# A change to a kernel

A Trainium2 kernel in Tile. Each change is traced through the code before it is run; then its result is given, and at the end why.

## The inputs

From the reference program:

~~~python
D_MODEL = 1024
BATCH = 1
SEQ = 1024
DEPTH = 2
N_META = 16
EPS = 1e-6
SSD_D_INNER = 2 * D_MODEL
SSD_HEAD_DIM = 64
SSD_HEADS = SSD_D_INNER // SSD_HEAD_DIM
SSD_GROUPS = 8
SSD_HPG = SSD_HEADS // SSD_GROUPS
SSD_STATE = 128
SSD_CONV = 4
SSD_CHUNK = 128
SSD_CONV_DIM = SSD_D_INNER + 2 * SSD_GROUPS * SSD_STATE
SSD_IN_DIM = SSD_D_INNER + SSD_CONV_DIM + SSD_HEADS
MLA_HEADS = 16
MLA_NOPE = 64
MLA_ROPE = 32
MLA_V = 64
MLA_QK = MLA_NOPE + MLA_ROPE
MLA_Q_RANK = 384
MLA_KV_RANK = 256
MLA_IN_DIM = MLA_Q_RANK + MLA_KV_RANK + MLA_ROPE
ROPE_THETA = 10000.0
ATTN_BLOCK = 128
D_FF = 4 * D_MODEL
N_SSD_LAYERS = (DEPTH + 1) // 2
N_MLA_LAYERS = DEPTH // 2
kernel_name = "hybrid_ssd_mla_meta_trunk"
_drawn_inputs = setup_inputs
def setup_inputs(seed: int = 0) -> dict:
    key = jax.random.key(seed)
    ks = jax.random.split(key, 24)
    f32 = jnp.float32
    def nrm(k, shape, fan_in):
        return jax.random.normal(k, shape, f32) * (fan_in ** -0.5)
    def gain(k, shape):
        return 1.0 + 0.02 * jax.random.normal(k, shape, f32)
    ns, nm = N_SSD_LAYERS, N_MLA_LAYERS
    dt0 = jnp.exp(jax.random.uniform(ks[7], (ns, SSD_HEADS), f32, np.log(1e-3), np.log(1e-1)))
    return {
        "x": jax.random.normal(ks[0], (BATCH, SEQ, D_MODEL), f32),
        "meta_tokens": jax.random.normal(ks[1], (N_META, D_MODEL), f32),
        "ln_mix": gain(ks[2], (DEPTH, D_MODEL)),
        "ln_mlp": gain(ks[3], (DEPTH, D_MODEL)),
        "ssd_w_in": nrm(ks[4], (ns, D_MODEL, SSD_IN_DIM), D_MODEL),
        "ssd_conv_w": nrm(ks[5], (ns, SSD_CONV, SSD_CONV_DIM), SSD_CONV),
        "ssd_conv_b": 0.02 * jax.random.normal(ks[6], (ns, SSD_CONV_DIM), f32),
        "ssd_dt_bias": dt0 + jnp.log(-jnp.expm1(-dt0)),
        "ssd_a_log": jnp.log(jax.random.uniform(ks[8], (ns, SSD_HEADS), f32, 1.0, 16.0)),
        "ssd_d": 1.0 + 0.1 * jax.random.normal(ks[9], (ns, SSD_HEADS), f32),
        "ssd_norm": gain(ks[10], (ns, SSD_D_INNER)),
        "ssd_w_out": nrm(ks[11], (ns, SSD_D_INNER, D_MODEL), SSD_D_INNER),
        "mla_w_in": nrm(ks[12], (nm, D_MODEL, MLA_IN_DIM), D_MODEL),
        "mla_q_a_norm": gain(ks[13], (nm, MLA_Q_RANK)),
        "mla_w_q_b": nrm(ks[14], (nm, MLA_Q_RANK, MLA_HEADS * MLA_QK), MLA_Q_RANK),
        "mla_kv_a_norm": gain(ks[15], (nm, MLA_KV_RANK)),
        "mla_w_kv_b": nrm(ks[16], (nm, MLA_KV_RANK, MLA_HEADS * (MLA_NOPE + MLA_V)), MLA_KV_RANK),
        "mla_q_norm": gain(ks[17], (nm, MLA_QK)),
        "mla_k_norm": gain(ks[18], (nm, MLA_QK)),
        "mla_w_out": nrm(ks[19], (nm, MLA_HEADS * MLA_V, D_MODEL), MLA_HEADS * MLA_V),
        "mlp_w_up": nrm(ks[20], (DEPTH, D_MODEL, D_FF), D_MODEL),
        "mlp_w_down": nrm(ks[21], (DEPTH, D_FF, D_MODEL), D_FF),
    }
def setup_inputs(seed=0):
    import zlib
    import numpy as np
    out = dict(_drawn_inputs(seed))
    spreads = {}
    factors = {'ln_mlp': 2.932,
     'ssd_norm': 3.664,
     'mla_q_a_norm': 8.0,
     'mla_kv_a_norm': 8.0,
     'mla_q_norm': 8.0,
     'mla_k_norm': 8.0}
    for name, (base, spread) in spreads.items():
        noise = np.random.default_rng([zlib.crc32(name.encode()), seed]).standard_normal(out[name].shape)
        drawn = base * np.exp(spread * noise) if base else spread * noise
        out[name] = __import__('jax').numpy.asarray(drawn.astype(out[name].dtype))
    for name, factor in factors.items():
        out[name] = (out[name] * factor).astype(out[name].dtype)
    return out
~~~

## The kernel

This version passes the check below. Parts that the changes do not touch are left out, as marked.

~~~python
import numpy as np
from contextlib import ExitStack
import concourse.bass as bass
import concourse.tile as tile
from concourse import mybir
from concourse.masks import make_identity
from concourse._compat import with_exitstack
F32 = mybir.dt.float32
F32R = mybir.dt.float32r
BF16 = mybir.dt.bfloat16
AF = mybir.ActivationFunctionType
ALU = mybir.AluOpType
AX = mybir.AxisListType
PSUM = bass.MemoryType.PSUM
DRAM = bass.MemoryType.DRAM
P = 128
D = 1024
KD = D // P
SEQ = 1024
META = 16
T = SEQ + META
# ... lines 22 to 27 stand in the diff
HPG = 4
HEADS = 32
CONVD = 4096
DFF = 4096
AH = 16
NOPE, ROPE, VD, QK = 64, 32, 64, 96
QR, KVR = 384, 256
NEG = -1.0e30
@with_exitstack
def trunk(ctx: ExitStack, tc, x, meta, ln_mix, ln_mlp, w_in, conv_w, conv_b, dt_bias, a_log, d_skip,
          ssd_norm, w_out, m_in, q_a_g, w_qb, kv_a_g, w_kvb, q_g, k_g, m_out, w_up, w_down,
          rope, out, dbg=None):
    nc = tc.nc
    V, S, G, PE = nc.vector, nc.scalar, nc.gpsimd, nc.tensor
    const = ctx.enter_context(tc.tile_pool(reuse_waits="tile", name="const", bufs=1))
    dram = ctx.enter_context(tc.tile_pool(reuse_waits="tile", name="dram", bufs=1, space=DRAM))
    right = ExitStack()
    actp = right.enter_context(tc.tile_pool(reuse_waits="tile", name="acts", bufs=1, side="right"))
    hn = actp.tile([P, KD, 2, T], F32R, name="hn")
    def x_rows(i):
        return meta if i == 0 else x[0, (i - 1) * P:i * P, :]
    xin_stack = ExitStack()
    xin = xin_stack.enter_context(tc.tile_pool(reuse_waits="tile", name="xin", bufs=4, side="right"))
    def x_load(i):
        xt = xin.tile([P, D], F32, name="xt")
        nc.sync.dma_start(xt[:CHUNKS[i][1], :], x_rows(i))
        return xt
    x_tiles = [x_load(i) for i in range(2)]
    g0 = xin.tile([P, D], F32, name="g0", bufs=1)
    nc.sync.dma_start(g0, ln_mix[0].partition_broadcast(P))
    x_tiles += [x_load(i) for i in range(2, 4)]
    ident = const.tile([P, P], F32, name="ident")
    make_identity(nc, ident)
    ones = const.tile([P, P], F32, name="ones")
    V.memset(ones, 1.0)
    tri = const.tile([P, P], F32, name="tri")
    G.affine_select(out=tri, in_=ones, compare_op=ALU.is_ge, fill=0.0, base=0,
                    pattern=[[1, P]], channel_multiplier=-1)
    mhalf = const.tile([P, 32], F32, name="mhalf")
    V.memset(mhalf, -0.5)
# ... lines 68 to 70 left out
    with tc.tile_pool(reuse_waits="tile", name="prows", bufs=1) as pr, \
            tc.tile_pool(reuse_waits="tile", name="prps", bufs=1, space=PSUM) as prps:
        rows = pr.tile([P, P], F32, name="rows")
        V.memset(rows, 0.0)
        for r0, src in ((R_MIX, ln_mix.rearrange("d (k p) -> (d k) p", p=P)),
# ... lines 76 to 80 left out
            nc.sync.dma_start(rows[r0:r0 + src.shape[0], :], src)
# ... lines 82 to 84 left out
        PE.transpose(tpp[:, 0, :], rows, ident)
        PE.transpose(tpp[:, 1, :], crow, ident)
        V.tensor_copy(prm, tpp[:, 0, :])
        V.tensor_scalar(cw, tpp[:, 1, :], 0.5, None, ALU.mult)
        V.tensor_scalar(prm[:, R_CB:R_CB + 32], prm[:, R_CB:R_CB + 32], 0.5, None, ALU.mult)
    def split_into(hi, lo, src, eng_hi, eng_lo):
        if eng_hi is S:
            S.copy(hi, src)
        else:
            eng_hi.tensor_copy(hi, src)
        eng_lo.tensor_tensor(lo, src, hi.bitcast(F32), ALU.subtract)
    def mm3(ps, pairs):
        n = len(pairs)
        for i, (whi, wlo, xhi, xlo) in enumerate(pairs):
            PE.matmul(ps, whi, xhi, start=i == 0, stop=False)
            PE.matmul(ps, whi, xlo, start=False, stop=False)
# ... lines 101 to 107 stand in the diff
        kt, m = src.shape[0] // P, src.shape[1]
        n = kt * m
        raw = wraw_pool.tile([P, WE], F32, name="wraw")
        nc.sync.dma_start(raw[:, :n].rearrange("p (k m) -> p k m", k=kt), src.rearrange("(k p) m -> p k m", p=P))
        hl = whl_pool.tile([P, 2, WE], F32R, name="whl")
        split_into(hl[:, 0, :n], hl[:, 1, :n], raw[:, :n], S, G)
        return [hl[:, i, :n].rearrange("p (k m) -> p k m", k=kt) for i in range(2)]
    def gain_split(h, row0, acts, sq_sum, pool, pieces):
        for k in range(KD):
            gn = prm[:, row0 + k:row0 + k + 1]
            for t0, n in pieces:
                ts = slice(t0, t0 + n)
                S.activation(acts[k][:, 0, ts], h[:, k, ts], AF.Copy, scale=gn)
                V.scalar_tensor_tensor(acts[k][:, 1, ts], h[:, k, ts], gn, acts[k][:, 0, ts].bitcast(F32),
                                       ALU.mult, ALU.subtract)
            for i, (t0, n) in enumerate(pieces):
                ts = slice(t0, t0 + n)
                if k == 0:
                    S.activation(sq_sum[:, ts], h[:, k, ts], AF.Square)
                else:
                    sq = pool.tile([P, 512], F32, name="sqk")[:, :n]
                    S.activation(sq, h[:, k, ts], AF.Square)
                    (V if k == KD - 1 or i == 0 else G).tensor_tensor(sq_sum[:, ts], sq_sum[:, ts], sq, ALU.add)
# ... lines 131 to 136 left out
    ssd = ExitStack()
    psm = ssd.enter_context(tc.tile_pool(reuse_waits="tile", name="psm", bufs=3, space=PSUM))
    psa = ssd.enter_context(tc.tile_pool(reuse_waits="tile", name="psa", bufs=2, space=PSUM))
    sp = ssd.enter_context(tc.tile_pool(reuse_waits="tile", name="sp", bufs=1))
    spb = ssd.enter_context(tc.tile_pool(reuse_waits="tile", name="spb", bufs=2))
    def proj_part(w, m, t0, n, evac):
        ps = psm.tile([P, 512], F32, name="psm")
# ... lines 144 to 148 left out
        for t0, n in THIRDS:
            proj_part(w, m, t0, n, evac)
    def x_chunk(i):
        c0, n = CHUNKS[i]
# ... lines 153 to 155 left out
        junk = xin.tile([P, D], F32, name="junk", bufs=1)
# ... lines 157 to 213 left out
    with tc.tile_pool(reuse_waits="tile", name="dtp", bufs=1) as dp:
# ... lines 215 to 231 left out
        done = 0
        for t0, n in THIRDS:
            if t0 == 0:
                for i in range(3):
                    x_chunk(i)
                done = 3
# ... lines 238 to 246 left out
        S.activation(e, e, AF.Exp, scale=-1.0)
# ... lines 248 to 269 left out
        for src, dst in ((v, dtk), (acs, ack)):
            ps = psa.tile([P, 9, HEADS], F32, name="tp")
# ... lines 272 to 283 left out
    spa = ssd.enter_context(tc.tile_pool(reuse_waits="tile", name="spa", bufs=2))
    def ssd_core(g, xT, bT, cT, zs):
        h0 = HPG * g
        gsq = spa.tile([P, T], F32, name="gsq")
        st = None
        for c, (c0, n) in enumerate(CHUNKS):
# ... lines 290 to 293 left out
            tp = psa.tile([P, 512], F32, name="tp")
# ... lines 295 to 341 left out
            sq = spa.tile([P, 2, P], F32, name="sq")
            S.activation(sq[:, :, :n], yc[:, :, :n], AF.Square)
            G.tensor_tensor(gsq[:, cs], sq[:, 0, :n], sq[:, 1, :n], ALU.add)
            yield
        srow = spa.tile([1, T], F32, name="srow", bufs=1)
        for t0, n in THIRDS:
            ps = psm.tile([P, 512], F32, name="psm")
            PE.matmul(ps[0:1, :n], ones[:, 0:1], gsq[:, t0:t0 + n], start=True, stop=True)
            S.copy(srow[:, t0:t0 + n], ps[0:1, :n])
# ... lines 351 to 353 left out
        V.tensor_scalar(gr, gr, 1.0 / 256.0, 4.0 * EPS, ALU.mult, ALU.add)
        G.tensor_tensor(gr, gr, mhalf[:TR, :TC], ALU.pow)
# ... lines 356 to 358 left out
    for g in range(GROUPS - 1):
        core = ssd_core(g, *cur)
        done = [0, 0]
        def between():
            done[0] += 1
            while done[1] * 6 < done[0] * 10:
                done[1] += 1
                next(core, None)
        cur = (*in_proj_bcx(g + 1, between), in_proj_z(g + 1, spa, between))
    right.close()
    right = ExitStack()
    hres = right.enter_context(tc.tile_pool(reuse_waits="tile", name="hres", bufs=1, side="right"))
    h = hres.tile([P, KD, T], F32, name="h")
    def out_cols(psp, name, acts, wsrc, m0, mn, pieces, first=False):
        whi, wlo = load_w(wsrc)
        for m in range(mn):
            ms = slice(m * P, (m + 1) * P)
            for t0, n in pieces:
                ts = slice(t0, t0 + n)
                ps = psp.tile([P, 512], F32, name=name)
                mm3(ps[:, :n], [(whi[:, k, ms], wlo[:, k, ms], a[:, 0, ts], a[:, 1, ts]) for k, a in enumerate(acts)])
                if first:
# ... lines 381 to 386 stand in the diff
        rb = spa.tile([P, T], F32, name="gsq")
        nc.sync.dma_start(rb, grs_d[g, :].partition_broadcast(P))
        raw = spa.tile([P, 2, T], F32, name="zs") if g % 2 == 0 else spb.tile([P, 2, T], F32, name="xT")
        nc.sync.dma_start(raw, gscr[g * 256:(g + 1) * 256, :].rearrange("(j p) t -> p j t", p=P))
        acts = []
        for j in range(2):
            k = 2 * g + j
            a = oap.tile([P, 2, T], F32R, name="oact")
            for t0, n in THIRDS:
                ts = slice(t0, t0 + n)
                V.scalar_tensor_tensor(raw[:, j, ts], raw[:, j, ts], prm[:, R_SN + k:R_SN + k + 1], rb[:, ts],
                                       ALU.mult, ALU.mult)
                split_into(a[:, 0, ts], a[:, 1, ts], raw[:, j, ts], S, G)
            acts.append(a)
# ... lines 401 to 407 stand in the diff
            xt = spb.tile([P, 3 + T], F32, name="pre")[:, :D]
            nc.sync.dma_start(xt[:n, :], x_rows(i))
            for b in range(2):
                ps = psm.tile([P, 4, P], F32, name="psm")
                for j in range(4):
                    PE.transpose(ps[:, j, :n], xt[:n, (4 * b + j) * P:(4 * b + j + 1) * P], ident[:n, :n])
                hs = h[:, 4 * b:4 * b + 4, c0:c0 + n]
                V.tensor_tensor(hs, hs, ps[:, :, :n], ALU.add)
            yield
    acts0 = ssd_acts(0)
    core = ssd_core(GROUPS - 1, *cur)
    outs = ssd_out(0, acts0, True)
    acts = ssd_acts(1)
    for i, _ in enumerate(core):
        if i in (1, 3):
            next(outs)
        if i == 4:
            outs = ssd_out(1, acts)
        if i in (5, 7):
            next(outs)
    res = residual()
    for g in range(2, GROUPS):
        for _ in ssd_out(g, ssd_acts(g)):
            next(res, None)
    for _ in res:
        pass
    ssd.close()
    oap_stack.close()
    if dbg == "ssd":
        for k in range(KD):
            nc.sync.dma_start(out[0, :, :].rearrange("t (k p) -> p k t", p=P)[:, k, :], h[:, k, META:])
        right.close()
        return
    def mlp(h, layer, pieces, tail=None):
        FC = 256
        with ExitStack() as st:
            ap_ = st.enter_context(tc.tile_pool(reuse_waits="tile", name="mact", bufs=KD))
            xs = [ap_.tile([P, 2, T], F32R, name="mx") for _ in range(KD)]
            one = st.enter_context(tc.tile_pool(reuse_waits="tile", name="mone", bufs=1))
            rb = one.tile([P, T], F32, name="rb")
            tp = st.enter_context(tc.tile_pool(reuse_waits="tile", name="mtmp", bufs=4))
            hp = st.enter_context(tc.tile_pool(reuse_waits="tile", name="mhid", bufs=4))
            pd = st.enter_context(tc.tile_pool(reuse_waits="tile", name="mpd", bufs=4, space=PSUM))
            pu = st.enter_context(tc.tile_pool(reuse_waits="tile", name="mpu", bufs=4, space=PSUM))
# ... lines 452 to 468 left out
            def up(c):
                hid = []
                for m in range(FC // P):
                    whi, wlo = load_w(w_up[layer, :, c * FC + m * P:c * FC + (m + 1) * P])
                    a = hp.tile([P, 2, T], F32R, name="hid")
                    for t0, n in pieces:
# ... lines 475 to 481 left out
                        split_into(a[:, 0, ts], a[:, 1, ts], r, S, G)
                    hid.append(a)
                return hid
            def down(c, hid, order):
                for m0 in (0, 4):
                    whi, wlo = load_w(w_down[layer, c * FC:(c + 1) * FC, m0 * P:(m0 + 4) * P])
                    for m, (t0, n) in order:
                        ms = slice(m * P, (m + 1) * P)
                        ts = slice(t0, t0 + n)
# ... lines 491 to 493 left out
                        V.tensor_tensor(h[:, m0 + m, ts], h[:, m0 + m, ts], ps[:, :n], ALU.add)
# ... lines 495 to 497 left out
            for c in range(nch):
                cur = up(c)
                if prev is not None:
                    down(c - 1, prev, order)
                prev = cur
            if tail is None:
                down(nch - 1, prev, order)
            else:
                tail(lambda p: down(nch - 1, prev, [(m, p) for m in range(KD)]), pieces)
    mlp(h, 0, THIRDS)
    if dbg == "mlp0":
        for k in range(KD):
            nc.sync.dma_start(out[0, :, :].rearrange("t (k p) -> p k t", p=P)[:, k, :], h[:, k, META:])
        right.close()
        return
    oscr = dram.tile([D, T], F32, name="oscr")
    hspill2 = dram.tile([P, KD, T], F32, name="hspill2")
    sums_d = dram.tile([AH, SEQ], F32, name="sums_d")
    rec_d = dram.tile([AH, SEQ], F32, name="rec_d")
    NQ = SEQ // P
# ... lines 518 to 524 stand in the diff
    tabs = lat_stack.enter_context(tc.tile_pool(reuse_waits="tile", name="tabs", bufs=1))
    cos2 = tabs.tile([P, 9, ROPE], F32, name="cos2")
    sin2 = tabs.tile([P, 9, ROPE], F32, name="sin2")
    qg = tabs.tile([P, QK], F32, name="qg")
    kg = tabs.tile([P, QK], F32, name="kg")
    idb = cst.tile([P, P], BF16, name="idb")
    maskb = cst.tile([P, 2 * P], BF16, name="maskb")
    maskq = cst.tile([P, P], F32, name="maskq")
    V.tensor_copy(idb, ident)
    nc.sync.dma_start(qg, q_g.partition_broadcast(P).rearrange("p o d -> p (o d)"))
    nc.sync.dma_start(kg, k_g.partition_broadcast(P).rearrange("p o d -> p (o d)"))
    gcol = cst.tile([QK, 2], F32, name="gcol")
    V.memset(gcol, 1.0)
    nc.sync.dma_start(gcol[:NOPE, 0:1], q_g.rearrange("o d -> d o")[:NOPE, :])
    nc.sync.dma_start(gcol[:NOPE, 1:2], k_g.rearrange("o d -> d o")[:NOPE, :])
# ... lines 540 to 561 stand in the diff
        V.tensor_copy(maskb[:, P:], mk)
        G.affine_select(out=maskq, in_=ng, compare_op=ALU.is_gt, fill=0.0, base=0,
                        pattern=[[1, P]], channel_multiplier=-1)
    with ExitStack() as st:
        sm = st.enter_context(tc.tile_pool(reuse_waits="tile", name="asm", bufs=1))
        sqp = st.enter_context(tc.tile_pool(reuse_waits="tile", name="asq", bufs=3))
        pt = st.enter_context(tc.tile_pool(reuse_waits="tile", name="apt", bufs=1, space=PSUM))
        pp = st.enter_context(tc.tile_pool(reuse_waits="tile", name="aps", bufs=4, space=PSUM))
        hsq = sm.tile([P, T], F32, name="hsq")
        sq = [sm.tile([P, T], F32, name=f"asq{i}") for i in range(2)]
        kpT = sm.tile([ROPE, T], F32, name="kpT")
        ap_ = st.enter_context(tc.tile_pool(reuse_waits="tile", name="aact", bufs=KD))
        xs = [ap_.tile([P, 2, T], F32R, name="ax") for _ in range(KD)]
        gain_split(h, R_MIX + KD, xs, hsq, sqp, THIRDS)
# ... lines 576 to 582 stand in the diff
        for m in range(6):
            mw = P if m < 5 else ROPE
            whi, wlo = load_w(m_in[0, :, m * P:m * P + mw])
            for t0, n in THIRDS:
                ts = slice(t0, t0 + n)
                ps = pp.tile([P, 512], F32, name="aps")
                mm3(ps[:mw, :n], [(whi[:, k, :], wlo[:, k, :], xs[k][:, 0, ts], xs[k][:, 1, ts])
                                  for k in range(KD)])
                if m == 5:
                    V.tensor_copy(kpT[:, ts], ps[:ROPE, :n])
                    continue
                if m in (0, 3):
                    S.activation(sq[m // 3][:, ts], ps[:, :n], AF.Square)
                else:
                    sqt = sqp.tile([P, 512], F32, name="sqk")[:, :n]
                    S.activation(sqt, ps[:, :n], AF.Square)
                    G.tensor_tensor(sq[m // 3][:, ts], sq[m // 3][:, ts], sqt, ALU.add)
                dst = qlat[m] if m < 3 else kvlat[m - 3]
                gn = prm[:, R_QA + m:R_QA + m + 1]
                S.activation(dst[:, 0, ts], ps[:, :n], AF.Copy, scale=gn)
# ... lines 603 to 627 stand in the diff
            k2 = sm.tile([P, 9, ROPE], F32, name=f"k2{w_}")[pr_, cs_, :]
            V.tensor_tensor(kr, pe[pr_, cs_, :], bc(rh, nn, ROPE), ALU.mult)
            V.tensor_tensor(k2, kr, kr, ALU.mult)
            V.tensor_reduce(sp_, k2, AX.X, ALU.add)
            V.tensor_scalar(sp_, sp_, 1.0 / QK, EPS, ALU.mult, ALU.add)
            V.tensor_tensor(ek[pr_, cs_], sp_, msk, ALU.mult)
            V.tensor_tensor(kr, kr, kg[pr_, NOPE:].unsqueeze(1).to_broadcast([nn, w_, ROPE]), ALU.mult)
            V.tensor_tensor(kpe[pr_, cs_, :], kr, cos2[pr_, cs_, :], ALU.mult)
            V.tensor_tensor(k2[:, :, 0:hd], kr[:, :, hd:], sin2[pr_, cs_, 0:hd], ALU.mult)
            V.tensor_tensor(k2[:, :, hd:], kr[:, :, 0:hd], sin2[pr_, cs_, hd:], ALU.mult)
# ... lines 638 to 643 stand in the diff
    qTl = [hb.tile([P, SEQ], F32R, name=f"qTl{i}") for i in range(NB)]
    kTh = [hb.tile([P, T], F32R, name=f"kTh{i}") for i in range(NB)]
    kTl = [hb.tile([P, T], F32R, name=f"kTl{i}") for i in range(NB)]
    NV, VW = 3, VD + 2
    vh = [hb.tile([P, 9, 2, VW], F32R, name=f"vh{i}") for i in range(NV)]
    vl = [hb.tile([P, 9, 2, VD], F32R, name=f"vl{i}") for i in range(NV)]
    for i in range(NB):
        G.memset(kTh[i][QK:QK + 1, :].bitcast(F32), 1.0)
    for i in range(NV):
        G.memset(vh[i][:, :, :, VD:].bitcast(F32), 1.0)
    sml = att.enter_context(tc.tile_pool(reuse_waits="tile", name="asml", bufs=2))
    ptl = att.enter_context(tc.tile_pool(reuse_waits="tile", name="aptl", bufs=3))
    fin = att.enter_context(tc.tile_pool(reuse_waits="tile", name="afin", bufs=2))
    pst = att.enter_context(tc.tile_pool(reuse_waits="tile", name="pst", bufs=2, space=PSUM))
    ppv = att.enter_context(tc.tile_pool(reuse_waits="tile", name="ppv", bufs=1, space=PSUM))
    ppj = att.enter_context(tc.tile_pool(reuse_waits="tile", name="ppj", bufs=5, space=PSUM))
    kq_tiles = {}
    def proj_tok(ps, lat, w, c0, n):
        k_n = len(lat)
        for i in range(k_n):
            xh, xl = lat[i][:, 0, c0:c0 + n], lat[i][:, 1, c0:c0 + n]
            PE.matmul(ps, xh, w[0][:, i, :], start=i == 0, stop=False)
            PE.matmul(ps, xh, w[1][:, i, :], start=False, stop=False)
            PE.matmul(ps, xl, w[0][:, i, :], start=False, stop=i == k_n - 1)
    def prep_kv(p):
        wkv = load_w(w_kvb[0, :, p * 256:(p + 1) * 256])
# ... lines 670 to 683 stand in the diff
            for i, c in enumerate(grp):
                vdh, vdl = vhp[:n, c, :, :VD], vlp[:n, c, :, :]
# ... lines 686 to 693 stand in the diff
            G.tensor_tensor(kq, kq, mhalf[pr_, 0:2 * w_].rearrange("p (c j) -> p c j", j=2), ALU.pow)
# ... lines 695 to 751 stand in the diff
            np_ = -(-nk // 512)
            step = 2 * (-(-nk // (2 * np_)))
            mx = sml.tile([P, 4], F32, name="mx", bufs=4)
            for b in range(np_):
                k0 = b * step
                n = min(step, nk - k0)
                ps = ppj.tile([P, 512], F32, name="ppj")
                last = b == np_ - 1
# ... lines 760 to 801 stand in the diff
                S.activation(pf[:n, :w_], ps[:n, :w_], AF.Exp, scale=float(QK) ** -0.5)
                (S.copy if c % 2 else V.tensor_copy)(ph[:n, :w_], pf[:n, :w_])
# ... lines 804 to 810 stand in the diff
        rc = fin.tile([P, NQ], F32, name="rc")
        nc.sync.dma_start(rc, sums_d[hh, :].rearrange("(p i) -> p i", i=NQ))
        V.reciprocal(rc, rc)
# ... lines 814 to 862 stand in the diff
        return
    mlp(h, 1, HALVES)
    with tc.tile_pool(reuse_waits="tile", name="oo", bufs=3) as oo, tc.tile_pool(name="opt", bufs=4, space=PSUM) as opt:
        for c in range(NQ):
            ot = oo.tile([P, D], F32, name="ot")
            for b in range(2):
                ps = opt.tile([P, 4, P], F32, name="otp")
                for i in range(4):
                    PE.transpose(ps[:, i, :], h[:, 4 * b + i, META + c * P:META + (c + 1) * P], ident)
                if b:
                    S.copy(ot[:, 512:], ps.rearrange("p i q -> p (i q)"))
                else:
                    V.tensor_copy(ot[:, :512], ps.rearrange("p i q -> p (i q)"))
            nc.sync.dma_start(out[0, c * P:(c + 1) * P, :], ot)
# ... lines 877 to 879 left out
def rope_table():
    inv = (1.0 / (10000.0 ** (np.arange(0, ROPE, 2, dtype=np.float32) / np.float32(ROPE)))).astype(np.float32)
# ... lines 882 to 884 left out
def kernel(**inputs):
# ... lines 886 to 890 left out
    host["rope"] = rope_table()
    for name, a in host.items():
        arrays[f"in_{name}_dram"] = a
        args.append(nc.dram_tensor(f"in_{name}_dram", a.shape, mybir.dt.from_np(a.dtype), kind="ExternalInput").ap())
    args.append(nc.dram_tensor("out_0_dram", (1, SEQ, D), F32, kind="ExternalOutput").ap())
# ... lines 896 to 899 left out
~~~

## The check

Each version is built for the chip and then run in the instruction-level simulator with its race detector on. The run must end, and the outputs must be finite and agree with the reference within bounds. A version can fail by a data race, a semaphore race, a deadlock, NaN or inf, wrong values, a read of memory that it has not written, or a refusal by the build. The simulator fills memory that was never written with NaN and refuses most reads of bytes that still belong to an earlier tile. Tile gives a tile its slot at its first write; tiles of one tag take their slots in the order in which the code first writes them, while other ready work may be reordered; a deadlock over slots is found when the kernel is built.

## Change 1, to the kernel above

~~~diff
--- before.py
+++ after.py
@@ -22,6 +22,7 @@
 EPS = 1e-6
 THIRDS = [(0, 348), (348, 346), (694, 346)]
 HALVES = [(META, 512), (META + 512, 512)]
+KCHUNKS = [(P * i, P) for i in range(SEQ // P)] + [(SEQ, META)]
 CHUNKS = [(0, META)] + [(META + P * i, P) for i in range(SEQ // P)]
 INNER = 2048
 GROUPS = 8
@@ -101,7 +102,7 @@
             PE.matmul(ps, wlo, xhi, start=False, stop=i == n - 1)
     def bc(ap, n, rep):
         return ap.unsqueeze(2).to_broadcast([n, ap.shape[1], rep])
-    WE = 1024
+    WE = 1152
     wraw_pool = ctx.enter_context(tc.tile_pool(reuse_waits="tile", name="wraw", bufs=2))
     whl_pool = ctx.enter_context(tc.tile_pool(reuse_waits="tile", name="whl", bufs=2))
     def load_w(src):
@@ -381,6 +382,7 @@
                     S.copy(h[:, m0 + m, ts], ps[:, :n])
                 else:
                     V.tensor_tensor(h[:, m0 + m, ts], h[:, m0 + m, ts], ps[:, :n], ALU.add)
+                yield
     oap_stack = ExitStack()
     oap = oap_stack.enter_context(tc.tile_pool(reuse_waits="tile", name="oacts", bufs=4, side="right"))
     def ssd_acts(g):
@@ -401,7 +403,9 @@
         return acts
     def ssd_out(g, acts, first=False):
         for m0 in (0, 4):
-            out_cols(psm, "psm", acts, w_out[0, g * 256:(g + 1) * 256, m0 * P:(m0 + 4) * P], m0, 4, THIRDS, first)
+            for _ in out_cols(psm, "psm", acts, w_out[0, g * 256:(g + 1) * 256, m0 * P:(m0 + 4) * P],
+                              m0, 4, THIRDS, first):
+                pass
             yield
     def residual():
         for i, (c0, n) in enumerate(CHUNKS):
@@ -518,7 +522,7 @@
     att = ExitStack()
     cst = att.enter_context(tc.tile_pool(reuse_waits="tile", name="acst", bufs=1))
     kpe = cst.tile([P, 9, ROPE], F32, name="kpe")
-    eq = cst.tile([P, 9], F32, name="eq")
+    eq = cst.tile([P, NQ], F32, name="eq")
     ek = cst.tile([P, 9], F32, name="ek")
     rkv = cst.tile([P, 9], F32, name="rkv")
     lat_stack = ExitStack()
@@ -540,22 +544,26 @@
     qcos = cst.tile([P, NQ, ROPE], F32, name="qcos")
     qsin = cst.tile([P, NQ, ROPE], F32, name="qsin")
     hd = ROPE // 2
+    KSPANS = ((slice(0, P), slice(0, 8), P), (slice(0, META), slice(8, 9), META))
     with tc.tile_pool(reuse_waits="tile", name="atmp", bufs=1) as tp:
         rp = tp.tile([P, 9, ROPE], F32, name="rp")
-        nc.sync.dma_start(rp[:META, 0, :], rope[0:META, :])
-        nc.sync.dma_start(rp[:, 1:9, :], rope[META:T, :].rearrange("(c p) d -> p c d", p=P))
+        nc.sync.dma_start(rp[:, 0:8, :], rope[0:SEQ, :].rearrange("(c p) d -> p c d", p=P))
+        nc.sync.dma_start(rp[:META, 8, :], rope[SEQ:T, :])
+        rq = tp.tile([P, NQ, ROPE], F32, name="rq")
+        nc.sync.dma_start(rq, rope[META:T, :].rearrange("(c p) d -> p c d", p=P))
         ng = tp.tile([P, P], F32, name="ng")
         V.memset(ng, NEG)
         mk = tp.tile([P, P], F32, name="mk")
-        for pr_, cs_ in ((slice(0, META), slice(0, 1)), (slice(0, P), slice(1, 9))):
+        for pr_, cs_, _ in KSPANS:
             V.tensor_copy(cos2[pr_, cs_, 0:hd], rp[pr_, cs_, 0:hd])
             V.tensor_copy(cos2[pr_, cs_, hd:], rp[pr_, cs_, 0:hd])
             V.tensor_scalar(sin2[pr_, cs_, 0:hd], rp[pr_, cs_, hd:], -1.0, None, ALU.mult)
             V.tensor_copy(sin2[pr_, cs_, hd:], rp[pr_, cs_, hd:])
         qgr = qg[:, NOPE:].unsqueeze(1).to_broadcast([P, NQ, ROPE])
-        V.tensor_tensor(qcos, cos2[:, 1:9, :], qgr, ALU.mult)
-        V.tensor_tensor(qsin[:, :, 0:hd], sin2[:, 1:9, 0:hd], qgr[:, :, hd:], ALU.mult)
-        V.tensor_tensor(qsin[:, :, hd:], sin2[:, 1:9, hd:], qgr[:, :, 0:hd], ALU.mult)
+        V.tensor_tensor(qcos[:, :, 0:hd], rq[:, :, 0:hd], qgr[:, :, 0:hd], ALU.mult)
+        V.tensor_tensor(qcos[:, :, hd:], rq[:, :, 0:hd], qgr[:, :, hd:], ALU.mult)
+        V.scalar_tensor_tensor(qsin[:, :, 0:hd], rq[:, :, hd:], -1.0, qgr[:, :, hd:], ALU.mult, ALU.mult)
+        V.tensor_tensor(qsin[:, :, hd:], rq[:, :, hd:], qgr[:, :, 0:hd], ALU.mult)
         V.tensor_copy(maskb[:, 0:P], ng)
         G.affine_select(out=mk, in_=ng, compare_op=ALU.is_gt, fill=0.0, base=0,
                         pattern=[[-1, P]], channel_multiplier=1)
@@ -576,7 +584,6 @@
         nc.sync.dma_start(hspill2[:, :, META:], h[:, :, META:])
         right.close()
         prep_stack = ExitStack()
-        wk = prep_stack.enter_context(tc.tile_pool(reuse_waits="tile", name="awk", bufs=2, side="right"))
         latp = prep_stack.enter_context(tc.tile_pool(reuse_waits="tile", name="alat", bufs=1, side="right"))
         kvlat = [latp.tile([P, 2, T], F32R, name=f"kvl{i}") for i in range(KVR // P)]
         qlat = [latp.tile([P, 2, T], F32R, name=f"ql{i}") for i in range(QR // P)]
@@ -603,25 +610,28 @@
                 V.scalar_tensor_tensor(dst[:, 1, ts], ps[:, :n], gn, dst[:, 0, ts].bitcast(F32),
                                        ALU.mult, ALU.subtract)
         tok = []
-        for i, src in enumerate((hsq, sq[0], sq[1])):
-            ps = pt.tile([P, 4 * 8 + P], F32, name=f"ptk{i}")
-            for c, (c0, n) in enumerate(CHUNKS):
-                PE.matmul(ps[:n, 4 * c:4 * c + P], src[:, c0:c0 + n], ones, start=True, stop=True)
-            tok.append(ps[:, 0:36].rearrange("p (c f) -> p c f", f=4)[:, :, 0])
+        for b, sets in enumerate((((hsq, CHUNKS[1:]), (sq[0], CHUNKS[1:])), ((hsq, KCHUNKS), (sq[1], KCHUNKS)))):
+            ps = pt.tile([P, 2, 4 * 8 + P], F32, name=f"ptk{b}")
+            for i, (src, chunks) in enumerate(sets):
+                for c, (c0, n) in enumerate(chunks):
+                    PE.matmul(ps[:n, i, 4 * c:4 * c + P], src[:, c0:c0 + n], ones, start=True, stop=True)
+                tok.append(ps[:, i, 0:36].rearrange("p (c f) -> p c f", f=4)[:, :, 0])
         pe = pt.tile([P, 9, ROPE], F32, name="pe")
-        for c, (c0, n) in enumerate(CHUNKS):
+        for c, (c0, n) in enumerate(KCHUNKS):
             PE.transpose(pe[:n, c, :], kpT[:, c0:c0 + n], ident[:ROPE, :ROPE])
-        for pr_, cs_, nn in ((slice(0, META), slice(0, 1), META), (slice(0, P), slice(1, 9), P)):
+        msq = sm.tile([P, NQ], F32, name="msq")
+        V.tensor_scalar(msq, tok[0][:, 0:NQ], EPS / D, EPS * EPS, ALU.mult, ALU.add)
+        V.scalar_tensor_tensor(eq, tok[1][:, 0:NQ], 1.0 / QR, msq, ALU.mult, ALU.add)
+        V.tensor_scalar(eq, eq, EPS, None, ALU.mult)
+        for pr_, cs_, nn in KSPANS:
             w_ = cs_.stop - cs_.start
             def small(name):
                 return sm.tile([P, 9], F32, name=f"{name}{w_}")[pr_, cs_]
             msh, rh, msk, sqk, sp_ = [small(n_) for n_ in ("msh", "rh", "msk", "sqk", "spe")]
-            V.tensor_scalar(msh, tok[0][pr_, cs_], 1.0 / D, EPS, ALU.mult, ALU.add)
+            V.tensor_scalar(msh, tok[2][pr_, cs_], 1.0 / D, EPS, ALU.mult, ALU.add)
             G.tensor_tensor(rh, msh, mhalf[pr_, 0:w_], ALU.pow)
             V.tensor_scalar(msh, msh, EPS, None, ALU.mult)
-            V.scalar_tensor_tensor(eq[pr_, cs_], tok[1][pr_, cs_], 1.0 / QR, msh, ALU.mult, ALU.add)
-            V.tensor_scalar(eq[pr_, cs_], eq[pr_, cs_], EPS, None, ALU.mult)
-            V.scalar_tensor_tensor(msk, tok[2][pr_, cs_], 1.0 / KVR, msh, ALU.mult, ALU.add)
+            V.scalar_tensor_tensor(msk, tok[3][pr_, cs_], 1.0 / KVR, msh, ALU.mult, ALU.add)
             G.tensor_tensor(rkv[pr_, cs_], msk, mhalf[pr_, 0:w_], ALU.pow)
             V.tensor_tensor(sqk, msk, rkv[pr_, cs_], ALU.mult)
             kr = sm.tile([P, 9, ROPE], F32, name=f"kr{w_}")[pr_, cs_, :]
@@ -638,6 +648,7 @@
             V.tensor_tensor(kpe[pr_, cs_, :], kpe[pr_, cs_, :], k2, ALU.add)
             V.tensor_tensor(kpe[pr_, cs_, :], kpe[pr_, cs_, :], bc(sqk, nn, ROPE), ALU.mult)
     lat_stack.close()
+    wk = prep_stack.enter_context(tc.tile_pool(reuse_waits="tile", name="awk", bufs=2, side="right"))
     hb = att.enter_context(tc.tile_pool(reuse_waits="tile", name="hb", bufs=1))
     NB = 3
     qTh = [hb.tile([P, SEQ], F32R, name=f"qTh{i}") for i in range(NB)]
@@ -670,14 +681,14 @@
         kt = kq_tiles["k", p] = wk.tile([P, 9, 2, QK], F32, name="kt")
         ksq = sml.tile([P, 9, 2], F32, name="ksq")
         vhp, vlp = vh[p % NV], vl[p % NV]
-        for grp in ([0], [1, 2], [3, 4], [5, 6], [7, 8]):
-            n = CHUNKS[grp[0]][1]
+        for grp in ([0, 1], [2, 3], [4, 5], [6, 7], [8]):
+            n = KCHUNKS[grp[0]][1]
             w_ = len(grp)
             cs_ = slice(grp[0], grp[0] + w_)
             ps = ppj.tile([P, 2, 2, P], F32, name="ppj")
             for i, c in enumerate(grp):
-                proj_tok(ps[:n, i, :, :], kvlat, wkv, CHUNKS[c][0], n)
-            sq = wk.tile([P, 2, 2, QK], F32, name="sqt", bufs=2)
+                proj_tok(ps[:n, i, :, :], kvlat, wkv, KCHUNKS[c][0], n)
+            sq = wk.tile([P, 2, 2, QK], F32, name="sqt", bufs=1)
             S.activation(sq[:n, :w_, :, :NOPE], ps[:n, :w_, :, :NOPE], AF.Square)
             V.tensor_reduce(ksq[:n, cs_, :], sq[:n, :w_, :, :NOPE], AX.X, ALU.add)
             S.copy(kt[:n, cs_, :, :NOPE], ps[:n, :w_, :, :NOPE])
@@ -686,8 +697,8 @@
                 S.activation(vdh, ps[:n, i, :, NOPE:], AF.Copy, scale=rkv[:n, c:c + 1])
                 V.scalar_tensor_tensor(vdl, ps[:n, i, :, NOPE:], rkv[:n, c:c + 1], vdh.bitcast(F32),
                                        ALU.mult, ALU.subtract)
-            yield
-        for pr_, cs_, n in ((slice(0, META), slice(0, 1), META), (slice(0, P), slice(1, 9), P)):
+            yield 0.66 * w_
+        for pr_, cs_, n in KSPANS:
             w_ = cs_.stop - cs_.start
             kq = ksq[pr_, cs_, :]
             V.scalar_tensor_tensor(kq, kq, 1.0 / QK, bc(ek[pr_, cs_], n, 2), ALU.mult, ALU.add)
@@ -695,57 +706,59 @@
             for j in range(2):
                 V.tensor_tensor(kt[pr_, cs_, j, :NOPE], kt[pr_, cs_, j, :NOPE], bc(ksq[pr_, cs_, j], n, NOPE), ALU.mult)
                 G.tensor_tensor(kt[pr_, cs_, j, NOPE:], kpe[pr_, cs_, :], bc(ksq[pr_, cs_, j], n, ROPE), ALU.mult)
-        yield
-    def prep_q(p):
-        wq = load_w(w_qb[0, :, p * 192:(p + 1) * 192])
-        qt = kq_tiles["q", p] = wk.tile([P, NQ, 2, QK], F32, name="qt")
-        qsq = sml.tile([P, NQ, 2], F32, name="qsq")
-        for b in range(NQ // 2):
-            ps = ppj.tile([P, 2, 192], F32, name="ppj")
-            for i in range(2):
-                proj_tok(ps[:, i, :], qlat, wq, META + (2 * b + i) * P, P)
-            sq = wk.tile([P, 2, 2, QK], F32, name="sqt", bufs=2)
-            psv = ps.rearrange("p c (j d) -> p (c j) d", d=QK)
-            S.activation(sq.rearrange("p c j d -> p (c j) d"), psv, AF.Square)
-            V.tensor_reduce(qsq[:, 2 * b:2 * b + 2, :], sq, AX.X, ALU.add)
-            S.copy(qt[:, 2 * b:2 * b + 2, :, :].rearrange("p c j d -> p (c j) d"), psv)
-            yield
-        V.scalar_tensor_tensor(qsq, qsq, 1.0 / QK, bc(eq[:, 1:9], P, 2), ALU.mult, ALU.add)
-        G.tensor_tensor(qsq, qsq, mhalf[:, 0:16].rearrange("p (c j) -> p c j", j=2), ALU.pow)
-        for j in range(2):
+        yield 0
+    QH = 4
+    def prep_q(r):
+        wq = load_w(w_qb[0, :, r * QH * QK:(r + 1) * QH * QK])
+        qt = kq_tiles["q", r] = wk.tile([P, NQ, QH, QK], F32, name="qt", bufs=1)
+        qsq = sml.tile([P, NQ, QH], F32, name="qsq")
+        for c in range(NQ):
+            ps = ppj.tile([P, QH, QK], F32, name="ppj")
+            proj_tok(ps, qlat, wq, META + c * P, P)
+            sq = wk.tile([P, QH, QK], F32, name="sqt", bufs=1)
+            S.activation(sq, ps, AF.Square)
+            V.tensor_reduce(qsq[:, c, :], sq, AX.X, ALU.add)
+            S.copy(qt[:, c, :, :], ps)
+            yield 1.47
+        V.scalar_tensor_tensor(qsq, qsq, 1.0 / QK, bc(eq, P, QH), ALU.mult, ALU.add)
+        G.tensor_tensor(qsq, qsq, mhalf.rearrange("p (c j) -> p c j", j=QH), ALU.pow)
+        for j in range(QH):
             tr = wk.tile([P, NQ, ROPE], F32, name="tr", bufs=1)
             qr = qt[:, :, j, NOPE:]
             G.tensor_tensor(tr[:, :, 0:hd], qr[:, :, hd:], qsin[:, :, 0:hd], ALU.mult)
             G.tensor_tensor(tr[:, :, hd:], qr[:, :, 0:hd], qsin[:, :, hd:], ALU.mult)
             G.tensor_tensor(qr, qr, qcos, ALU.mult)
             G.tensor_tensor(qr, qr, tr, ALU.add)
-        qtv = qt.rearrange("p c j d -> p (c j) d")
-        V.tensor_tensor(qtv, qtv, bc(qsq.rearrange("p c j -> p (c j)"), P, QK), ALU.mult)
-        yield
+            if j % 2:
+                qtv = qt[:, :, j - 1:j + 1, :]
+                for c in (0, 4):
+                    V.tensor_tensor(qtv[:, c:c + 4], qtv[:, c:c + 4],
+                                    qsq[:, c:c + 4, j - 1:j + 1].unsqueeze(3).to_broadcast([P, 4, 2, QK]), ALU.mult)
+        yield 0
     def prep_head(hh):
-        j, s = hh % 2, hh % NB
-        kt, qt = kq_tiles["k", hh // 2], kq_tiles["q", hh // 2]
-        for grp in ([0], [1, 2, 3, 4], [5, 6, 7, 8]):
+        j, jq, s = hh % 2, hh % QH, hh % NB
+        kt, qt = kq_tiles["k", hh // 2], kq_tiles["q", hh // QH]
+        for grp in ([0, 1, 2, 3], [4, 5, 6, 7], [8]):
             ps = ppj.tile([P, 512], F32, name="ppj")
-            c0 = CHUNKS[grp[0]][0]
+            c0 = KCHUNKS[grp[0]][0]
             w_ = 0
             for c in grp:
-                n = CHUNKS[c][1]
+                n = KCHUNKS[c][1]
                 PE.transpose(ps[:QK, w_:w_ + n], kt[:n, c, j, :], ident[:n, :n])
                 w_ += n
             S.activation(kTh[s][:QK, c0:c0 + w_], ps[:QK, :w_], AF.Copy, scale=gcol[:, 1:2])
             V.scalar_tensor_tensor(kTl[s][:QK, c0:c0 + w_], ps[:QK, :w_], gcol[:, 1:2],
                                    kTh[s][:QK, c0:c0 + w_].bitcast(F32), ALU.mult, ALU.subtract)
-            yield
+            yield 0.3
         for b in range(2):
             ps = ppj.tile([P, 512], F32, name="ppj")
             for i in range(4):
-                PE.transpose(ps[:QK, i * P:(i + 1) * P], qt[:, 4 * b + i, j, :], ident)
+                PE.transpose(ps[:QK, i * P:(i + 1) * P], qt[:, 4 * b + i, jq, :], ident)
             bs = slice(b * 512, (b + 1) * 512)
             S.activation(qTh[s][:QK, bs], ps[:QK, :], AF.Copy, scale=gcol[:, 0:1])
             V.scalar_tensor_tensor(qTl[s][:QK, bs], ps[:QK, :], gcol[:, 0:1], qTh[s][:QK, bs].bitcast(F32),
                                    ALU.mult, ALU.subtract)
-            yield
+            yield 0.3
         mcol = sml.tile([P, NQ], F32, name="mcol")
         for i in range(NQ):
             nk = META + P * (i + 1)
@@ -760,42 +773,43 @@
                 PE.matmul(ps[:, :n], qTh[s][:QK, i * P:(i + 1) * P], kTh[s][:QK, k0:k0 + n], start=True, stop=True)
                 V.tensor_reduce(mx[:, b:b + 1], ps[:, :n - P if last else n], AX.X, ALU.max)
                 if last:
-                    junk = sml.tile([P, P], F32, name="junk")
+                    junk = sml.tile([P, P], F32, name="junk", bufs=1)
                     V.tensor_tensor_reduce(out=junk, in0=ps[:, n - P:n], in1=maskq, scale=1.0, scalar=mx[:, b:b + 1],
                                            op0=ALU.add, op1=ALU.max,
                                            accum_out=mcol[:, i:i + 1] if np_ == 1 else mx[:, np_:np_ + 1])
             if np_ > 1:
                 V.tensor_reduce(mcol[:, i:i + 1], mx[:, :np_ + 1], AX.X, ALU.max)
-            yield
+            yield 0.3
         ps = ppj.tile([P, P], F32, name="ppj")
         PE.transpose(ps[:NQ, :], mcol, ident)
         mrow = sml.tile([NQ, P], F32R, name="mrow")
         V.tensor_scalar(mrow, ps[:NQ, :], -1.0, None, ALU.mult)
         nc.sync.dma_start(qTh[s][QK:QK + 1, :].bitcast(F32).rearrange("o (i q) -> o i q", i=NQ), mrow.bitcast(F32))
-        yield
+        yield 0.1
     def attend(hh):
         p, j, s = hh // 2, hh % 2, hh % NB
         vhp, vlp = vh[p % NV], vl[p % NV]
         ou = fin.tile([P, SEQ], F32, name="ou")
         for half in range(2):
             po = ppv.tile([P, 512], F32, name="ppv")
-            kbs = list(range(0, 5 + 4 * half))
-            for c in kbs:
-                c0, n = CHUNKS[c]
-                d = c - 1 - 4 * half
-                x0 = 0 if d < 0 else min(P * d, 256)
+            p0 = META + 512 * half
+            nkb = 5 + 4 * half
+            for c in range(nkb):
+                c0, n = KCHUNKS[c]
+                x0 = max(0, c0 - p0)
+                if 64 < 512 - x0 < 256:
+                    x0 = 256
                 w_ = 512 - x0
                 ks_, qs_ = slice(c0, c0 + n), slice(512 * half + x0, 512 * half + 512)
-                diag = c > 0 and d >= 0
+                off = p0 + x0 - c0
+                diag = off < P
                 ps = pst.tile([P, 512], F32, name="pst")
                 PE.matmul(ps[:n, :w_], kTh[s][:QK, ks_], qTl[s][:QK, qs_], start=True, stop=False)
                 PE.matmul(ps[:n, :w_], kTl[s][:QK, ks_], qTh[s][:QK, qs_], start=False, stop=False)
                 PE.matmul(ps[:n, :w_], kTh[s][:QK + 1, ks_], qTh[s][:QK + 1, qs_], start=False, stop=not diag)
                 if diag:
-                    if d == 3:
-                        PE.matmul(ps[:, 0:2 * P], idb, maskb, start=False, stop=True)
-                    else:
-                        PE.matmul(ps[:, 0:P], idb, maskb[:, P:], start=False, stop=True)
+                    mw = min(w_, P - off)
+                    PE.matmul(ps[:n, :mw], idb[:, :n], maskb[:, P + off:P + off + mw], start=False, stop=True)
                 ph = ptl.tile([P, 512], F32R, name="ph")
                 pl = ptl.tile([P, 512], F32R, name="pl")
                 pf = ptl.tile([P, 512], F32, name="pf")
@@ -804,7 +818,7 @@
                 (V if c % 3 == 1 else G).tensor_tensor(pl[:n, :w_], pf[:n, :w_], ph[:n, :w_].bitcast(F32), ALU.subtract)
                 PE.matmul(po[:VW, x0:], vhp[:n, c, j, :], ph[:n, :w_], start=c == 0, stop=False)
                 PE.matmul(po[:VD, x0:], vlp[:n, c, j, :], ph[:n, :w_], start=False, stop=False)
-                PE.matmul(po[:VW, x0:], vhp[:n, c, j, :], pl[:n, :w_], start=False, stop=c == kbs[-1])
+                PE.matmul(po[:VW, x0:], vhp[:n, c, j, :], pl[:n, :w_], start=False, stop=c == nkb - 1)
                 yield
             S.copy(ou[:VD + 1, 512 * half:512 * half + 512], po[:VD + 1, :])
         nc.sync.dma_start(sums_d[hh:hh + 1, :], ou[VD:VD + 1, :])
@@ -814,49 +828,64 @@
         nc.sync.dma_start(rec_d[hh, :].rearrange("(p i) -> p i", i=NQ), rc)
         for half in range(2):
             hs = slice(512 * half, 512 * half + 512)
-            rb = fin.tile([VD, 512], F32, name="rb", bufs=1)
+            rb = ptl.tile([P, 512], F32, name="pf")[:VD, :]
             nc.sync.dma_start(rb, rec_d[hh, hs].partition_broadcast(VD))
             G.tensor_tensor(ou[:VD, hs], ou[:VD, hs], rb, ALU.mult)
         nc.sync.dma_start(oscr[hh * VD:(hh + 1) * VD, META:], ou[:VD, :])
-    def interleave(main, side, n_main, n_side):
-        done = 0
-        for i, _ in enumerate(main):
-            while done * n_main < (i + 1) * n_side:
-                next(side, None)
-                done += 1
-        for _ in side:
-            pass
     def chain(*gens):
         for g in gens:
             yield from g
-    for _ in chain(prep_q(0), prep_kv(0), prep_q(1), prep_kv(1), prep_head(0), prep_head(1)):
-        pass
-    for hh in range(AH):
-        side, n_side = [], 0
-        if hh // 2 + 2 < AH // 2:
-            side.append((prep_q if hh % 2 else prep_kv)(hh // 2 + 2))
-            n_side += 5 if hh % 2 else 6
-        if hh + 2 < AH:
-            side.append(prep_head(hh + 2))
-            n_side += 14
-        interleave(attend(hh), chain(*side), 14, n_side)
-    prep_stack.close()
-    att.close()
-    hres1 = ctx.enter_context(tc.tile_pool(reuse_waits="tile", name="hres1", bufs=1, side="right"))
-    h = hres1.tile([P, KD, T], F32, name="h1")
-    nc.sync.dma_start(h[:, :, META:], hspill2[:, :, META:])
-    with tc.tile_pool(reuse_waits="tile", name="oa1", bufs=4) as oap, tc.tile_pool(name="or1", bufs=3) as orp, \
-            tc.tile_pool(reuse_waits="tile", name="ops", bufs=4, space=PSUM) as ops:
+    def paced(main, n_main, side, total):
+        spent = 0.0
+        for i, _ in enumerate(main):
+            while spent * n_main < (i + 1) * total:
+                step = next(side, None)
+                if step is None:
+                    break
+                spent += step
+        for _ in side:
+            pass
+    def out_proj():
+        nonlocal h
+        prep_stack.close()
+        hres1 = ctx.enter_context(tc.tile_pool(reuse_waits="tile", name="hres1", bufs=1, side="right"))
+        h = hres1.tile([P, KD, T], F32, name="h1")
+        nc.sync.dma_start(h[:, :, META:], hspill2[:, :, META:])
+        oap = oacts.enter_context(tc.tile_pool(reuse_waits="tile", name="oa1", bufs=3, side="right"))
+        orp = oacts.enter_context(tc.tile_pool(reuse_waits="tile", name="or1", bufs=2, side="right"))
         for kk in range(4):
             acts = []
             for k in (2 * kk, 2 * kk + 1):
                 raw = orp.tile([P, SEQ], F32, name="oraw")
                 nc.sync.dma_start(raw, oscr[k * P:(k + 1) * P, META:])
                 a = oap.tile([P, 2, T], F32R, name="oact")
-                split_into(a[:, 0, META:], a[:, 1, META:], raw, S, G)
+                for t0, n in HALVES:
+                    split_into(a[:, 0, t0:t0 + n], a[:, 1, t0:t0 + n], raw[:, t0 - META:t0 - META + n], S, G)
                 acts.append(a)
             for m0 in (0, 4):
-                out_cols(ops, "ops", acts, m_out[0, kk * 256:(kk + 1) * 256, m0 * P:(m0 + 4) * P], m0, 4, HALVES)
+                for _ in out_cols(ppj, "ppj", acts, m_out[0, kk * 256:(kk + 1) * 256, m0 * P:(m0 + 4) * P],
+                                  m0, 4, HALVES):
+                    yield 1.3
+    oacts = ExitStack()
+    outs = out_proj()
+    for _ in chain(prep_q(0), prep_kv(0), prep_kv(1), prep_head(0), prep_head(1)):
+        pass
+    CH, CK, CQ = 4.2, 5.9, 11.8
+    NW = AH // QH
+    for r in range(NW):
+        h0 = QH * r
+        main = chain(*[attend(h0 + i) for i in range(QH)])
+        if r < NW - 1:
+            side = chain(prep_head(h0 + 2), prep_kv(2 * r + 2), prep_head(h0 + 3), prep_q(r + 1),
+                         prep_head(h0 + 4), prep_kv(2 * r + 3), prep_head(h0 + 5))
+            paced(main, 14 * QH, side, 4 * CH + 2 * CK + CQ)
+        else:
+            side = chain(prep_head(h0 + 2), prep_head(h0 + 3), (next(outs) for _ in range(48)))
+            paced(main, 14 * QH, side, 2 * CH + 48 * 1.3)
+    for _ in outs:
+        pass
+    att.close()
+    oacts.close()
     if dbg == "mla":
         for k in range(KD):
             nc.sync.dma_start(out[0, :, :].rearrange("t (k p) -> p k t", p=P)[:, k, :], h[:, k, META:])
~~~

### Trace

1. The hunks in order.
   - `KCHUNKS`: key chunks at 0, 128, ..., 1024(16).
   - `WE` 1024→1152: tags `wraw`, `whl`.
   - `out_cols` becomes a generator, drained in `ssd_out`.
   - `eq` becomes [P,8].
   - The rope tables follow `KSPANS`; `rq` feeds `qcos`/`qsin`.
   - `wk` opens after `lat_stack.close()`.
   - Statistics move to two PSUM tiles, `ptk0` and `ptk1`.
   - `prep_kv` uses new groups; `sqt` has bufs=1.
   - `prep_q` takes four heads, with `qt` bufs=1.
   - `prep_head` uses `jq` and new groups; `junk` has bufs=1.
   - `attend` gets new chunks and mask slices; `rb` uses tag `pf`.
   - `interleave` becomes `paced`, and the output projection becomes a generator run inside the last round.

2. Weights. `prep_q` loads 3·384 = 1152 elements, exactly `WE`. `wraw` grows by 1024 B and `whl` by 2048 B, 3072 B in all. At the attention peak `sqt` returns 1536 B, `fin` 2048 B and `junk` 512 B, while `qsq` adds 128 B. `qt` is 2·6144 before and 1·12288 after. The net is about 0.9 KiB less than before, so that peak fits. In the SSD phase 3 KiB is added to a total whose lines are left out.

3. Statistics. `ptk` is [P,2,160] F32 = 1280 B, one bank. Does a `start=True` in set 1 spoil set 0? It clears bits, not data, and every matmul is a complete group. Set 0 uses columns 0–159 and set 1 uses 160–319. Column 4c survives chunk c+1, which starts at 4c+4. `tok[0]`, `tok[1]` are query-aligned and `tok[2]`, `tok[3]` key-aligned. `eq` = (q/QR + EPS·h/D + EPS²)·EPS, as before. Each vector operation reads one PSUM tensor. Banks: 3+4 = 7.

4. Rope. `rq` holds rows META..T, and `qsin[:, :, 0:hd]` is −sin times the upper gain, the old product. `cos2` chunk 8 is written on 16 partitions, and `KSPANS` reads only those.

5. Mask. `maskb[k, P+y]` is NEG for k > y, and columns below P are all NEG.
   - Half 0, c=0: x0=0, off=16, mw=112, columns 144:256.
   - c=3: x0 goes 368→256, off=−112, mw=240, columns 16:256.
   - c=4: x0=496, w=16, mw=16.
   - Half 1, c=3: off=144, no mask. c=4: off=16. c=8: n=16, x0=496, off=0, with `idb[:, :16]`.

   Each masks exactly key position > query position. `po` starts with c=0 over all 512 columns, so later partial writes accumulate on set bits.

6. `prep_q` shapes. `ps` is 1536 B. `mhalf` has 32 columns = 8·4. `qtv[:, c:c+4]` has three free dimensions, and its broadcast has steps 4, 1, 0, which three 3-D patterns hold. `qt` has one slot: `prep_q(r+1)` follows `prep_head(h0+3)`, the last reader of round r. `kt` has two slots, and each new pair comes after the head that last reads the old one.

7. Pacing in rounds 0–2. Does any side step overwrite `kTh[s]`, `qTh[s]` or `vh` that a main head still needs? These tiles are allocated once and reused by index, so only the traced order protects them. total = 40.4 and 56 main steps give 0.721 per step. `prep_head` costs 13·0.3+0.1 = 4.0, `prep_kv` 5.94 and `prep_q` 11.76.
   - `prep_head(h0+3)` writes slot h0%3 once spent is 9.94. At i=12 the budget is 9.38; at i=13 it is 10.1. It begins at i=13, the 14th yield of `attend(h0)`, after its last score matmul. Safe by one step.
   - `prep_head(h0+4)` begins near i=35, past 27.
   - `prep_kv(2r+3)` reuses `vh[2r%3]` near i=41, past 27.
   - `prep_head(h0+5)` begins near i=49, past 41.

8. Pacing in round 3, h0=12. `side = chain(prep_head(h0 + 2), prep_head(h0 + 3), ...)` has no `prep_kv` in between, and `2 * CH + 48 * 1.3` = 70.8, or 1.264 per step. Slots: 14%3=2, 15%3=0 and 12%3=0. Heads 15 and 12 share `kTh[0]`, `kTl[0]`, `qTh[0]`, `qTl[0]`.
   - i=0: budget 1.26, spent 1.5. i=1: 2.53, spent 2.7. i=2: 3.79, spent 3.9.
   - i=3: budget 5.06. `prep_head(14)` ends at 4.0, then `prep_head(15)` runs its three key groups and the first query group, spent 5.2.

   So after only four of the 14 steps of `attend(12)`, its keys and half its queries are replaced by head 15's. Half 0 c=4 and all of half 1 are still to come. Tile orders accesses as traced, so the overwrite is an ordered write followed by reads: no race, but the wrong head's data.

9. Consequence. Row QK of `qTh[0]` holds minus the row maximum. It is replaced only by the DMA at the end of `prep_head(15)`, at spent 8.0, inside i=6 (budgets: i=5 7.59, i=6 8.85). Half 1 c=0 (i=5) and c=1 (i=6, traced before its yield) therefore compute exp of head 15's scores minus head 12's maxima. `prep_head(15)` writes its second query group at i=4, so those 512 queries are head 15's.
   The gains `mla_q_norm` and `mla_k_norm` are about 8. Norms are near 8·√96, so the scaled score has a deviation near 64·96/√96/√96 = 64. Row maxima lie near 200, and two heads' maxima differ by tens. fp32 exp overflows past about 88. Over 512 queries and 256 keys a few excesses are likely, more so if tokens share a common direction. `pf` = inf gives `ph` = inf, then `pl` = inf − inf = NaN, which enters `po`, `oscr` and the final sum. Without an excess, head 12 is still plainly wrong but finite.

10. Output projection. `outs` yields 2·4·2 = 16 times per kk, and 48 steps cover kk 0–2, which read heads 0–11, already stored. kk=3 comes after the main loop. The right side needs 33280+24960+8192 = 66432 B against the 70272 B released. `nonlocal h` rebinds the tile that `out_cols` uses. `oact` bufs=3 holds two live tiles. No cycle appears.

11. Weighing. The overwrite in step 8 is certain on every schedule, since it lies in the traced order. It can show as wrong values or as overflow. With stale maxima and scores this wide, inf followed by NaN is the likelier first sign, with finite wrong values second. The unseen SSD space total is a small remaining risk. The forecast is a failure by NaN or inf.

Verdict before the run: it produces NaN or inf (chance of passing: 3 in 100).

### Result

The version produced NaN or inf.

~~~text
NonfiniteError: dt.float32@pst_23364_set:[[512, 128], [1, 512]]_acted has 4 nonfinite elements, 0.006103515625%
~~~

## Trying a fix

Step 8 found the overwrite and step 9 the overflow. The message's `pst` tile with an `_acted` suffix is the score tile read by `AF.Exp`; 4 nonfinite of 128·512 elements is 0.0061%. `prep_head(15)` must follow `attend(12)`, yet precede `outs`, whose first step closes `prep_stack`.

~~~diff
--- before.py
+++ after.py
@@ -881,6 +881,8 @@
             paced(main, 14 * QH, side, 4 * CH + 2 * CK + CQ)
         else:
-            side = chain(prep_head(h0 + 2), prep_head(h0 + 3), (next(outs) for _ in range(48)))
-            paced(main, 14 * QH, side, 2 * CH + 48 * 1.3)
+            paced(attend(h0), 14, prep_head(h0 + 2), CH)
+            main = chain(*[attend(h0 + i) for i in range(1, QH)])
+            side = chain(prep_head(h0 + 3), (next(outs) for _ in range(48)))
+            paced(main, 14 * (QH - 1), side, CH + 48 * 1.3)
     for _ in outs:
         pass
~~~

All of `attend(12)` is now traced before head 15 enters slot 0. At 66.6/42 per step `prep_head(15)` ends during `attend(13)`, before `outs` releases `wk` and long before `attend(15)`. Rounds 0 to 2 keep their order, which recounts as safe. No tile grows. The remaining risk is a hidden fault in the output projection, which the first run may not have reached. Chance of passing: 88 in 100.

The patched version passed the check.

The run bears out the traced order as the fault. The patch cures it; the patched version was not run on a chip. It gives up the overlap of `prep_head(15)` and the first output-projection steps with `attend(12)`. Rounds 0 to 2 keep their single chain, where `prep_head(h0 + 3)` still starts right behind the last score matmuls of `attend(h0)`, with no main step between them. A start condition per head inside `paced` would be another place to mend.

## Why change 1 failed

The code allocates these tiles once and reuses them by index. Tile orders the accesses to such a tile as they are traced and does not know which head's data a read wants, so a refill must be traced after the last read of its slot. Before the change, `interleave` drained `prep_head(hh + 2)` within `attend(hh)`, which reads another slot. The wrong order is part of the program itself, so a chip would also compute wrong data (not run).

The trace in hindsight. Step 8 decided it, by running the last round's pacing separately from rounds 0–2. Its spent values 1.5, 2.7, 3.9 and 5.2 recount correctly. Step 9's placing of the stale maxima in two full-width tiles agrees with the reported shape.

Step 9's choice of overflow over finite wrong values rested on an estimate of score spread, and the result bears it out. Step 2 left the SSD-phase space total open because its lines are not printed. The version was built and run, so that total fits. Step 10's account of the output projection holds in the patched version, which passed.

To carry over. When side work that refills index-reused buffers is paced by a cost ratio, recompute for each round, the last one especially, the main step at which each refill begins, and compare it with the last read of that slot.
